# A change to a kernel

A Trainium2 kernel in raw Bass. Each change is traced through the code before it is run; then its result is given, and at the end why.

## The inputs

From the reference program:

~~~python
D_MODEL = 1024
BATCH = 1
SEQ = 512
DEPTH = 1
DEC_BATCH = 8
DEC_SEQ = 16
PAST_LEN = 512
CHUNK = 64
N_MEM = 256
EPS = 1e-6
GDN_HEADS = 4
GDN_DK = 128
GDN_DV = 128
GDN_CONV = 4
GDN_QK = GDN_HEADS * GDN_DK
GDN_V = GDN_HEADS * GDN_DV
GDN_CONV_DIM = 2 * GDN_QK + GDN_V
SC_DIM = 256
SC_GROUPS = 4
SC_CONV = 3
SB_HEADS = 4
SB_DH = 64
SB_W = SB_HEADS * SB_DH
SB_BLOCK = 128
D_MIX = GDN_V + SC_DIM + SB_W
IN_SIZES = (GDN_QK, GDN_QK, GDN_V, GDN_V, GDN_HEADS, GDN_HEADS,
            SC_DIM, SC_DIM, SC_DIM, SB_W, SB_W, SB_W)
D_IN = 2 * GDN_QK + 2 * GDN_V + 2 * GDN_HEADS + 3 * SC_DIM + 3 * SB_W
MEM_HEADS = 4
MEM_DH = 128
MEM_W = MEM_HEADS * MEM_DH
D_FF = 2816
FFN_CONV = 3
kernel_name = "hybrid_streaming_encoder_step"
F32 = jnp.float32
~~~

The reference program's inputs, by name, type and shape:

~~~text
x_prompt: float32 [1, 512, 1024]
x_sample: float32 [8, 16, 1024]
mem_prompt: float32 [1, 256, 1024]
state_gdn: float32 [1, 8, 4, 128, 128]
cache_gdn_conv: float32 [1, 8, 3, 1536]
cache_sc_conv: float32 [1, 8, 2, 256]
cache_sb_k: float32 [1, 8, 512, 4, 64]
cache_sb_v: float32 [1, 8, 512, 4, 64]
cache_mem_k: float32 [1, 8, 256, 4, 128]
cache_mem_v: float32 [1, 8, 256, 4, 128]
cache_ffn_conv: float32 [1, 8, 2, 2816]
norm_mix_g: float32 [1, 1024]
w_in: float32 [1, 1024, 3592]
gdn_conv_w: float32 [1, 4, 1536]
gdn_A_log: float32 [1, 4]
gdn_dt_bias: float32 [1, 4]
gdn_norm_g: float32 [1, 128]
sc_conv_w: float32 [1, 3, 256]
sc_norm_g: float32 [1, 256]
sb_norm_g: float32 [1, 256]
w_mix_out: float32 [1, 1024, 1024]
norm_mem_g: float32 [1, 1024]
mem_in_norm_g: float32 [1, 1024]
w_mq: float32 [1, 1024, 512]
w_mk: float32 [1, 1024, 512]
w_mv: float32 [1, 1024, 512]
mq_norm_g: float32 [1, 128]
mk_norm_g: float32 [1, 128]
w_mo: float32 [1, 512, 1024]
norm_ffn_g: float32 [1, 1024]
w_gate: float32 [1, 1024, 2816]
w_up: float32 [1, 1024, 2816]
ffn_conv_w: float32 [1, 3, 2816]
w_down: float32 [1, 2816, 1024]
~~~

## The kernel

This version passes the check below. Parts that the changes do not touch are left out, as marked.

~~~python
import concourse.bass as bass
from concourse import mybir
from contextlib import ExitStack
import math
F32 = mybir.dt.float32
F32R = mybir.dt.float32r
ALU = mybir.AluOpType
ACT = mybir.ActivationFunctionType
AX = mybir.AxisListType
P = 128
D_MODEL, SEQ, DEC_BATCH, DEC_SEQ, PAST_LEN = 1024, 512, 8, 16, 512
KD = D_MODEL // P
TOK = SEQ + DEC_BATCH * DEC_SEQ
PT = SEQ // P
NT = TOK // P
HALF = TOK // 2
N_MEM, EPS = 256, 1e-6
HEADS, DK = 4, 128
GDN_DIM = 3 * HEADS * DK
SC_DIM, SB_W, SB_DH = 256, 256, 64
# ... lines 21 to 29 left out
BLK = 2048
LEVELS = 7
# ... lines 32 to 43 left out
EARLY = 1152
ARENA = 16512
R0 = ARENA
R1 = R0 + NT * D_MODEL * 4
R2 = R1 + 2 * KD * TOK * 4
RF = R2 + 5 * BLK * 4
R3 = R2 + 6 * BLK * 4
CQ = R3 + 16 * TOK * 4
KT = CQ + 2 * TOK * 4
YB = KT + 2 * TOK * 4
TILE = 2048
# ... lines 55 to 61 left out
def hybrid_step(nc, A, O):
    ctx = ExitStack()
    with ctx:
        at_r5 = [R5]
        def at(name, shape, offset, dt=F32):
            return nc.alloc_sbuf_tensor_at(name, shape, dt, offset=offset)
        def keep(name, shape, dt=F32):
            n = 4
            for s in shape[1:]:
                n *= s
            t = at(name, shape, at_r5[0], dt)
            at_r5[0] += (n + 31) // 32 * 32
            return t
        def sem(name):
            return ctx.enter_context(nc.semaphore(name))
        def spread(ap, axis, shape):
            return ap.unsqueeze(axis).to_broadcast(shape)
        xres = at("xres", [P, NT, D_MODEL], R0)
        mhi = at("mhi", [P, KD, N_MEM], EARLY, F32R)
        memT = at("memT", [P, KD, N_MEM], RF)
        mlo = at("mlo", [P, KD, N_MEM], RF, F32R)
        scr = [at(f"scr{n}", [P, HEADS, P], R0 + 2048 * n) for n in range(10)]
        att_a = [at(f"att_a{n}", [P, 640], R0 + 5152 * n) for n in range(DEEP)]
        att_m = [at(f"att_m{n}", [P, 648], R0 + 5152 * n + 2560 if n < 3 else MEMV) for n in range(DEEP)]
# ... lines 86 to 89 left out
        SLOT = (EARLY, EARLY + 4096, EARLY + 8192, MEMV - 4096, RF, RF + 4096,
# ... lines 91 to 95 left out
        XT = [at(f"XT{n}", [P, HEADS, P], EARLY + TILE * n) for n in range(NT)]
        qkD = [at(f"qkD{n}", [P, HEADS, P], EARLY + TILE * (NT + n) if n < 2 else RF + TILE * (n - 2)) for n in range(NT)]
        LT = [at(f"LT{n}", [P, HEADS, P], R5 + TILE * n) for n in range(NT)]
        BT = TILE // 2
        XTb = [at(f"XTb{n}", [P, HEADS, BLOCK], R0 + TILE * (1, 1, 3, 3, 5)[n] + BT * (n % 2)) for n in range(NT)]
        Xb = [at(f"Xb{n}", [P, HEADS, BLOCK], MEMV - 4096 + BT * n if n < PT else R0 + TILE * 5 + BT) for n in range(NT)]
        lmb = [at(f"lmb{n}", [P, HEADS, BLOCK], MEMV + BT * n if n < PT else CQ + BT * (n - PT)) for n in range(LM_RING)]
        stS = at("stS", [P, DEC_BATCH, HEADS, P], R1 + 20480)
        stP = [at(f"stP{n}", [P, HEADS, P], R1 + 20480 + 16384 + 2048 * n) for n in range(2)]
        mkraw = [at(f"mkraw{n}", [P, 2, 512], R1 + 12288 + 4096 * n if n < 7 else EARLY) for n in range(DEC_BATCH)]
        kmT = [at(f"kmT{n}", [P, HEADS, N_MEM], EARLY + 4096 * n if n < 3 else R5 + 3328 + 4096 * (n - 3) if n < 5
                  else R1 + 4096 * (n - 5)) for n in range(DEC_BATCH)]
# ... lines 108 to 114 stand in the diff
        mxlo = at("mxlo", [P, KD, TOK], R1, F32R)
        sqA = [at(f"sqA{n}", [P, TOK], EARLY + 2560 * n if n < 4 else RF + 2560 * (n - 4) if n < 7 else SLOT[3]) for n in range(8)]
        sumrow = at("sumrow", [P, TOK], EARLY + 4 * 2560)
        qdiag = [at(f"qdiag{n}", [P, HEADS, P], EARLY + TILE * n) for n in range(2)]
# ... lines 119 to 126 left out
        cq = at("cq", [P, 2, TOK], CQ)
        cq_odd = [at(f"cq_odd{n}", [P, SEQ], o) for n, o in enumerate((R0 + 18016, R3 + 38912))]
# ... lines 129 to 132 left out
        xhi = at("xhi", [P, KD, TOK], R0, F32R)
        xlo = at("xlo", [P, KD, TOK], R3 + KD * TOK * 4, F32R)
        SQX = (0, 1, 2, 1)
        mrow = [at(f"mrow{n}", [P, D_MODEL], CQ + 4096 * n) for n in range(2)]
# ... lines 137 to 150 left out
        pz = [at(f"pz{n}", [P, HEADS, 2, P], RF + 2 * TILE * n) for n in range(2)]
        act = at("act", [P, FT, TOK], R3)
        half_block = KD // 2
        S_HI = [EARLY + 5120 * n for n in range(3)] + [R0 + 14848]
# ... lines 155 to 157 left out
        v1, v2, v3 = [at(f"v{n + 1}", [P, HALF], (RF + 3 * TILE, R0 + 12288, R0 + 13568)[n]) for n in range(3)]
        lead_hi, lead_lo = [at(f"lead_{n}", [P, LEAD, TOK], R0 + LEAD * TOK * 4 * i, F32R) for i, n in enumerate(("hi", "lo"))]
        first_hi, first_lo = [at(f"first_{n}", [P, FIRST, TOK], EARLY + FIRST * TOK * 4 * i, F32R) for i, n in enumerate(("hi", "lo"))]
        ckv = keep("ckv", [P, NT, 512])
        yc = keep("yc", [P, 2, TOK])
        scC = at("scC", [P, 2, TOK], at_r5[0] - 2 * TOK * 4)
        w8pad = at("w8pad", [P, KD, 32], MEMV)
        memkT = keep("memkT", [P, HEADS, N_MEM])
        assert at_r5[0] == MEMV
        memv = keep("memv", [P, 2, 512])
        at_cb = at_r5[0]
        cb = [keep(f"cb{n}", [P, 672]) for n in range(2)]
        LTb = [at(f"LTb{n}", [P, HEADS, BLOCK], at_cb + BT * n) for n in range(NT)]
        smp_v, smp_kb, smp_kd = [at(f"smp_{n}", [P, HEADS, P], o) for n, o in
                                 (("v", at_cb), ("kb", at_cb + 2688), ("kd", RF + 3 * TILE))]
        xn3 = [at(f"xn3{n}", [P, D_MODEL], at_r5[0] - 2 * 2688 - 4096 * (2 - n)) for n in range(2)]
# ... lines 174 to 179 stand in the diff
        same64 = keep("same64", [P, P])
        lmask = keep("lmask", [P, LEVELS, P])
        at_ones = at_r5[0] - (5 + LEVELS) * P * 4
        T_AT = {"gate": (R0, R0 + 6144), "up": (RF, at_ones)}
        traw = {n: at(f"traw_{n}", [P, 3, half_block, P], o[0]) for n, o in T_AT.items()}
        tlo = {n: at(f"tlo_{n}", [P, 3, half_block, P], o[0], F32R) for n, o in T_AT.items()}
        thi = {n: at(f"thi_{n}", [P, 3, half_block, P], o[1], F32R) for n, o in T_AT.items()}
        S_LO.append(at_r5[0])
        slo = [at(f"slo{n}", [P, half_block, HALF], o, F32R) for n, o in enumerate(S_LO)]
        sraw = [at(f"sraw{n}", [P, half_block, HALF], o) for n, o in enumerate(S_LO)]
        xq = {(0, 0): at("xq11", [P, half_block, HALF], RF), (0, 1): at("xq12", [P, half_block, HALF], at_ones),
              (1, 0): at("xq21", [P, half_block, HALF], R3 + 51200), (1, 1): at("xq22", [P, half_block, HALF], R3 + 46080)}
        bident = keep("bident", [P, BLOCK])
        newm = keep("newm", [P, 224])
        newi = keep("newi", [P, 224])
        own8 = keep("own8", [P, DEC_BATCH])
        add4 = keep("add4", [P, 8])
        lanes = keep("lanes", [P, LANES])
        epsc = keep("epsc", [P, 1])
        nA = keep("nA", [P, HEADS])
# ... lines 200 to 206 left out
        stat = keep("stat", [P, 3, 40])
        gains = keep("gains", [P, 2, KD])
        mstat = keep("mstat", [P, 4, NT, HEADS])
        qscale = keep("qscale", [P, 2, NT, HEADS])
        gba = keep("gba", [P, NT, 8])
        beta = keep("beta", [P, NT, HEADS])
        gdec = keep("gdec", [P, NT, HEADS])
        gtmp = keep("gtmp", [P, 4, NT, HEADS])
        gcs = keep("gcs", [P, NT, 4, HEADS])
# ... lines 216 to 221 stand in the diff
        etot = keep("etot", [P, NT, HEADS])
        etotS = keep("etotS", [P, HEADS, DEC_BATCH])
        cst = keep("cst", [P, 12, 27])
        scst = keep("scst", [P, 2, 18])
# ... lines 226 to 229 left out
        assert at_r5[0] <= 229344, at_r5[0]
        bank = [ctx.enter_context(nc.psum_tensor(f"bank{b}", [P, 512], F32)) for b in range(8)]
        bank_full = [sem(f"bank_full{b}") for b in range(8)]
        bank_free = [sem(f"bank_free{b}") for b in range(8)]
        w_loaded = [sem(f"w_loaded{n}") for n in range(3)]
        s = {n: sem(n) for n in (
# ... lines 236 to 242 stand in the diff
            "max_ready", "prob_ready", "om_hi", "qz_ready", "ffn_conv", "ffn_silu", "ahi_ready",
            "alo_ready", "out_sb", "out_mk", "out_mv", "out_rows", "out_frows", "out_pstate", "out_sstate",
            "quarters", "s_raw", "s_hi", "s_lo", *[f"t{n}_{k}" for n in ("raw", "hi", "lo") for k in ("gate", "up")],
            "rows_kept", "rows_back", "tap_ready", "out_y", "dve_chain", "act_chain", "pool_chain")}
        def flat(t):
            return t[:, :, :].rearrange("p a b -> p (a b)")
# ... lines 249 to 259 left out
        def last_level(i):
            return LEVELS - 2 if i < PT else SAMPLE_LEVELS - 1
# ... lines 262 to 265 left out
        def tri(i):
            return uptri if i < PT else up16
# ... lines 268 to 278 left out
        def filled(eng, key):
            b, n = use[key]
            eng.wait_ge(bank_full[b], n)
            return b
        def evacuated(eng, key):
            b, n = use[key]
# ... lines 285 to 287 left out
        def items_at(e):
            return [n if 0 <= n < NI else None for n in (e, e - 2, e - 3, e - 4)]
# ... lines 290 to 294 left out
        def passed(eng, key):
            kind, what = ends[key]
            if kind == "bank":
                filled(eng, what)
            else:
                eng.wait_ge(s["kstep"], what)
# ... lines 301 to 336 left out
        NI = 20
# ... lines 338 to 340 left out
        GN = (4, 5, 6, 7, 0, 1, 2, 3)
# ... lines 342 to 357 left out
        def _(pe):
# ... lines 359 to 368 left out
            def done(ins, key):
                ins.then_inc(bank_full[use[key][0]], 1)
# ... lines 371 to 432 left out
            def down(name, half, blks, left, tiles, ready=None, behind=lambda i: None, cut=lo_cut):
# ... lines 434 to 437 left out
                for i in blks:
                    cut(pe, i)
                    wh, wl = wv(whi, i), wv(wlo, i)
                    for kk in range(blocks[i][1]):
                        if ready:
                            ready(half, k)
                        hi, lo = left(half, k)
# ... lines 445 to 458 left out
            def rows_tiles(name, half, blks, left, ts):
# ... lines 460 to 462 left out
                for i in blks:
# ... lines 464 to 466 left out
                    for b, t in zip(bs, ts):
                        tt = slice(t * P, (t + 1) * P)
                        for kk in range(blocks[i][1]):
                            hi, lo = left(half, k + kk)
# ... lines 471 to 513 left out
            def turn_probs(n):
# ... lines 515 to 517 left out
                lo = 640 - nb * P
# ... lines 519 to 576 left out
            def ready_x(h, k):
# ... lines 578 to 589 left out
                if k == 7:
# ... lines 591 to 593 left out
                    for t in range(NT):
                        ins = T.transpose(bank[b][:, 8 * t:8 * t + 8], rx[0:8, t * P:(t + 1) * P], ident[0:8, 0:8])
# ... lines 596 to 603 left out
            for h in range(2):
                b = take(("gates", h))
# ... lines 606 to 610 left out
                done(ins, ("gates", h))
            def turn_gates():
                evacuated(pe, ("gates", 0))
                evacuated(pe, ("gates", 1))
                pe.wait_ge(s["add4_ready"], 1)
                b = take(("gates", 2))
                for t in range(NT):
                    ins = T.matmul(bank[b][:, 8 * t:8 * t + 8], gT[:, t * P:(t + 1) * P], add4[:, :], start=True, stop=True)
                done(ins, ("gates", 2))
            def turn_keys():
                for t in range(NT):
                    evacuated(pe, ("ck", 0, t))
                for hp in range(2):
                    for g, ts in enumerate(((0, 1, 2, 3), (4,))):
                        b = take(("kT", hp, g))
                        for j, t in enumerate(ts):
                            ins = T.transpose(bank[b][:, j * P:(j + 1) * P], ckv[:, t, hp * P:(hp + 1) * P], ident[:, :])
# ... lines 628 to 639 left out
            def norm_columns():
# ... lines 641 to 643 left out
                for t in range(NT):
                    ins = T.matmul(bank[b][:, 8 * t:8 * t + 8], sumrow[:, t * P:(t + 1) * P],
                                   ident[:, :].rearrange("p (g r) -> p g r", r=32)[:, :, 0:2], start=True, stop=True)
                done(ins, ("norms", 0))
            ring[0] = "woven"
            for u, (name, i, c, h) in enumerate(UNITS):
# ... lines 650 to 667 left out
                    turn_values(back)
                if valued is not None:
                    values(valued)
# ... lines 671 to 676 stand in the diff
                if i == PT:
                    T.matmul(bank[b][:, 8:8 + HEADS * DEC_BATCH], ones[:, :], flat(gown), start=True, stop=True)
                done(T.matmul(bank[b][:, 4:8], (ones if i < PT else same16)[:, :], gdec[:, i, :],
# ... lines 680 to 686 stand in the diff
                    b = take((name, i))
                    for h in range(HEADS):
                        ins = T.matmul(bank[b][:, h * P:(h + 1) * P], qkvz[:, 4 + h, tt], qkvz[:, f0 + h, tt],
                                       start=True, stop=True)
                    done(ins, (name, i))
# ... lines 692 to 698 stand in the diff
            decay_rows(0)
            for i in range(NT):
                if i > 0:
# ... lines 702 to 735 left out
            def turn_vk(i):
                tt = slice(i * P, (i + 1) * P)
                for name, f0 in (("Vt", 8), ("Kt", 4)):
                    b = take((name, i))
                    for h in range(HEADS):
                        ins = T.transpose(bank[b][:, h * P:(h + 1) * P], qkvz[:, f0 + h, tt], ident[:, :])
# ... lines 742 to 749 left out
            for i in range(PT):
                evacuated(pe, ("dX", LEVELS - 2, i))
                b = take(("X", LEVELS - 2, i))
                for h in range(HEADS):
                    ins = T.transpose(packed(b)[upper, h, :], XT[i][upper, h, upper], ident[upper, upper])
                done(ins, ("X", LEVELS - 2, i))
            turn_vk(0)
            for i in range(PT):
                evacuated(pe, ("X", LEVELS - 2, i))
                b = take(("Y", LEVELS - 1, i))
                for h in range(HEADS):
                    ins = T.matmul(packed(b)[lower, h, :], LT[i][upper, h, lower], Xb[i][upper, h, :], start=True, stop=True)
                done(ins, ("Y", LEVELS - 1, i))
            for i in range(PT):
                evacuated(pe, ("Y", LEVELS - 1, i))
                b = take(("dX", LEVELS - 1, i))
                for h in range(HEADS):
                    ins = T.matmul(packed(b)[upper, h, :], Xb[i][lower, h, :], XT[i][lower, h, lower], start=True, stop=True)
                done(ins, ("dX", LEVELS - 1, i))
            def w_part(i):
                evacuated(pe, ("dX", (LEVELS if i < PT else SAMPLE_LEVELS) - 1, i))
# ... lines 771 to 1087 left out
        def _(sp):
# ... lines 1089 to 1202 left out
            for i in range(B_DN[0][0] + 2, NB):
                load_w(i)
                if i == B_DN[0][0] + 2:
                    passed(sp, ("dn", 0, LEAD - 1))
# ... lines 1207 to 1218 left out
        def _(pool):
# ... lines 1220 to 1228 left out
            G.memset(ones[:, :], 1.0).then_inc(s["ones_ready"], 1)
            link(G.memset(ident[:, :], 0.0))
            sel(out=ident[:, :], in_=ident[:, :], compare_op=ALU.not_equal, fill=1.0, base=0, pattern=[[-1, P]],
                channel_multiplier=1).then_inc(s["ident_ready"], 1)
            def cut_lo(i):
                pool.wait_ge(s["w_hi_ready"], i + 1)
                G.tensor_tensor(wv(wlo, i), wv(wraw, i), wv(whi, i).bitcast(F32), ALU.subtract)\
# ... lines 1236 to 1238 left out
            link(G.tensor_tensor(add4[:, :], ident[:, 0:8], ident[:, 32:40], ALU.add))
            link(G.tensor_tensor(add4[:, :], add4[:, :], ident[:, 64:72], ALU.add))
            G.tensor_tensor(add4[:, :], add4[:, :], ident[:, 96:104], ALU.add).then_inc(s["add4_ready"], 1)
# ... lines 1242 to 1256 left out
            sel(out=uptri[:, :], in_=ones[:, :], compare_op=ALU.is_ge, fill=0.0, base=0, pattern=[[1, P]],
# ... lines 1258 to 1266 left out
            link(sel(out=s64, in_=s64, compare_op=ALU.is_ge, fill=0.0, base=0, pattern=[[-64, 2], [0, 64]],
                     channel_multiplier=1))
            link(sel(out=s64, in_=s64, compare_op=ALU.is_ge, fill=0.0, base=63, pattern=[[64, 2], [0, 64]],
                     channel_multiplier=-1))
            sel(out=own8[:, :], in_=own8[:, :], compare_op=ALU.is_ge, fill=0.0, base=DEC_SEQ - 1,
                pattern=[[DEC_SEQ, DEC_BATCH]], channel_multiplier=-1)
            link(G.memset(pick[:, :], 0.0))
            G.memset(pick[:, 32:33], 1.0)
            G.tensor_copy(lmask[:, 0, :], ident[:, :])
            for l in range(1, LEVELS):
                m = 1 << l
# ... lines 1278 to 1283 left out
            for l in range(LEVELS):
                up = lmask[:, l + 1, :] if l < LEVELS - 1 else uptri[:, :]
                link(G.tensor_tensor(lmask[:, l, :], up, lmask[:, l, :], ALU.subtract))
            link(G.tensor_copy(lmask[lower, 0:LEVELS - 1, upper], lmask[lower, 0:LEVELS - 1, lower]))
            link(G.tensor_copy(bident[upper, :], ident[upper, upper]))
            link(G.tensor_copy(bident[lower, :], ident[lower, lower]))
            link(G.tensor_tensor(newi[:, 0:P], same16[:, :], up16[:, :], ALU.subtract))
            for q in range(1, 8):
                link(G.tensor_tensor(newi[:, 0:16], newi[:, 0:16], newi[:, 16 * q:16 * q + 16], ALU.add))
            link(G.tensor_copy(newm[0:64, 96:112], newi[0:64, 0:16]))
            link(G.tensor_copy(newm[64:P, 112:128], newi[64:P, 0:16]))
            G.tensor_scalar(newi[:, :], newm[:, :], -1.0, 1.0, ALU.mult, ALU.add).then_inc(s["consts"], 1)
            past = [n for n in range(NI) if not is_sample(n)]
# ... lines 1297 to 1302 left out
            def decays(i):
                pool.wait_ge(s["dt_ready"], i + 1)
                if i >= 2:
                    pool.wait_ge(s["lt_ready"], i - 1)
                G.tensor_tensor(scr[8 + i % 2][:, :, :], scr[4 + i % 2][:, :, :],
                                spread(tri(i)[:, :], 1, [P, HEADS, P]), ALU.mult).then_inc(s["dtu_ready"], 1)
            def level_mask(n):
                l, i = LM_ORDER[n]
                if n >= LM_RING:
                    filled(pool, ("Y",) + LM_ORDER[n - LM_RING])
                G.tensor_tensor(lmb[n % LM_RING][:, :, :], LTb[i][:, :, :], spread(lmask[:, l, upper], 1, [P, HEADS, BLOCK]),
                                ALU.mult).then_inc(s["lm_ready"], 1)
# ... lines 1315 to 1324 stand in the diff
            for i in range(NT):
                if i + 1 < NT:
                    decays(i + 1)
                pool.wait_ge(s["lb_ready"], i + 1)
                link(G.tensor_tensor(XTb[i][:, :, :], LTb[i][:, :, :], spread(lmask[:, 0, upper], 1, [P, HEADS, BLOCK]), ALU.mult))
                G.tensor_tensor(XTb[i][:, :, :], spread(bident[:, :], 1, [P, HEADS, BLOCK]), XTb[i][:, :, :], ALU.subtract)\
# ... lines 1331 to 1341 left out
            passed(pool, B_SB)
# ... lines 1343 to 1347 left out
            for h in range(HEADS):
                if h >= 2:
                    filled(pool, ("dSs", h - 2, 1))
                G.tensor_tensor(vmask[h % 2][:, :, :], spread(smp_vn[:, h, :], 1, [P, DEC_BATCH, P]),
                                spread(own8[:, :], 2, [P, DEC_BATCH, P]), ALU.mult).then_inc(s["vm_ready"], 1)
            for n, f in enumerate(GN):
# ... lines 1354 to 1356 left out
                G.tensor_tensor(mxlo[:, f, :], mixed(f), mxhi[:, f, :].bitcast(F32), ALU.subtract)\
                    .then_inc(s["ylo_ready"], 1)
            passed(pool, B_MV[1])
# ... lines 1360 to 1365 left out
            for k in range(2):
                G.tensor_tensor(xq[0, k][:, :, :], quarter(hhi, 0, k).bitcast(F32), quarter(hlo, 0, k).bitcast(F32), ALU.add)\
                    .then_inc(s["quarters"], 1)
            def weight_sums(kind, j):
                i, t = gu_block(kind, j), traw[kind]
                pool.wait_ge(w_loaded[i % 3], 16 * (i // 3 + 1))
                passed(pool, gu_block(kind, j - 1))
                w = wv(wraw, i)
                G.tensor_tensor(t[:, 0], corner(w, 0, 1), corner(w, 0, 0), ALU.subtract)
                G.tensor_tensor(corner(w, 0, 1), corner(w, 1, 1), corner(w, 0, 1), ALU.subtract).then_inc(s["traw_" + kind], 1)
                pool.wait_ge(s["traw_" + kind], 2 * seventh(kind, j) - 1)
                link(G.tensor_tensor(t[:, 1], corner(w, 1, 1), t[:, 0], ALU.subtract))
                G.tensor_tensor(t[:, 2], corner(w, 1, 0), t[:, 1], ALU.subtract).then_inc(s["traw_" + kind], 1)
# ... lines 1379 to 1383 left out
        def _(act_e):
# ... lines 1385 to 1391 left out
            def cut_hi(i):
# ... lines 1393 to 1395 left out
                elif i >= 2:
                    passed(e, i - 2)
# ... lines 1398 to 1404 left out
            def rstd(col, n=1, width=D_MODEL, sem="rstd_ready"):
                link(V(stat[:, 1, col:col + n], stat[:, 0, col:col + n], ACT.Ln, bias=epsc[:, :], scale=1.0 / width))
                V(stat[:, 2, col:col + n], stat[:, 1, col:col + n], ACT.Exp, scale=-0.5).then_inc(s[sem], 1)
# ... lines 1408 to 1415 left out
            def token_hi(p):
                e.wait_ge(s[f"x_loaded{p}"], 16)
                for k in (2 * p, 2 * p + 1):
                    V(xhi[:, k, :], xT[:, k, :], ACT.Copy, scale=gains[:, 0, k:k + 1]).then_inc(s["xhi_ready"], 1)
# ... lines 1420 to 1440 left out
            V(rx[:, :], rx[:, :], ACT.Exp, scale=-0.5).then_inc(s["rx_ready"], 1)
# ... lines 1442 to 1447 left out
            for t in range(NT):
                b = filled(e, ("ck", 0, t))
                V(ckv[:, t, :], bank[b][:, :], ACT.Copy, scale=rcol[:, t:t + 1]).then_inc(bank_free[b], 1)
# ... lines 1451 to 1476 left out
            scale = SB_DH ** -0.5
            def sb_in(n):
# ... lines 1479 to 1486 left out
                for g, (c0, c1) in enumerate(((640 - w, 640),) if kind == "p" else ((0, 512), (512, 640))):
# ... lines 1488 to 1490 left out
                    V(att_m[n % DEEP][:, c0:c1], z, ACT.Sigmoid, scale=-scale).then_inc(bank_free[b], 1)
# ... lines 1492 to 1497 left out
            def to_sbuf_half(dst, key, h):
                b = filled(e, key)
# ... lines 1500 to 1533 left out
            def values_out(n):
                x = SB_ITEMS[n][1]
                if x >= 2:
                    passed(e, ("av", n - 2))
                b = filled(e, ("ov", n))
                V(ovs[x % 2][:, :], bank[b][:, 0:P], ACT.Copy).then_inc(bank_free[b], 1)
            for u, (name, i, c, h) in enumerate(UNITS):
                if c == 0 and h == 0:
                    cut_hi(i + 1)
                key, ct = (name, c, h), (u - 8) // 2
# ... lines 1544 to 1548 left out
                if name == "sC":
                    to_sbuf_half(scC[:, c, :], key, h)
                elif name != "sx":
# ... lines 1552 to 1555 left out
                    conv_half(ct, key, h)
# ... lines 1557 to 1575 left out
            e.preload_act_table_set(LN_EXP)
            def decay_source(i):
# ... lines 1578 to 1587 stand in the diff
            link(V(gtmp[:, 1], gtmp[:, 3], ACT.Abs))
            link(V(gtmp[:, 1], gtmp[:, 1], ACT.Exp, scale=-1.0))
            V(gtmp[:, 1], gtmp[:, 1], ACT.Ln, bias=ones[:, 0:1])
            V(nA[:, :], alog[:, :], ACT.Exp).then_inc(s["gates_act"], 1)
            b = filled(e, ("norms", 0))
            V(lnr[:, :, :, :].rearrange("p t h e -> p (t h e)"), bank[b][:, 0:8 * NT], ACT.Ln, bias=epsc[:, :]).then_inc(bank_free[b], 1)
            z_out(1)
            e.wait_ge(s["gates"], 1)
            filled(e, ("z", NI - 1, 0))
# ... lines 1597 to 1603 stand in the diff
                for g in range(2):
                    ins = V(LTb[i][half64(g), :, :], LT[i][half64(g), :, half64(g)], ACT.Copy)
                ins.then_inc(s["lb_ready"], 1)
            for i in range(NT):
# ... lines 1608 to 1614 left out
                ins.then_inc(s["small_exp"], 1)
                e.wait_ge(s["dif_ready"], i + 1)
                V(scr[4 + i % 2][:, :, :], scr[4 + i % 2][:, :, :], ACT.Exp).then_inc(s["dt_ready"], 1)
                if i >= 2:
                    e.wait_ge(s["lt_ready"], i - 1)
                b = filled(e, ("grow", i))
                V(scr[6 + i % 2][:, :, :], quad(b), ACT.Exp).then_inc(bank_free[b], 1)
                if i + 2 < NT:
                    decay_source(i + 2)
# ... lines 1624 to 1629 stand in the diff
            blocks_out(PT)
            for l, i in LM_ORDER:
                b = filled(e, ("Y", l, i))
# ... lines 1633 to 1640 left out
            for i in range(PT):
                b = filled(e, ("X", LEVELS - 2, i))
                V(Xb[i][upper, :, :], packed(b)[upper, :, :], ACT.Copy).then_inc(bank_free[b], 1)
            for i in range(PT):
                b = filled(e, ("Y", LEVELS - 1, i))
                V(Xb[i][lower, :, :], packed(b)[lower, :, :], ACT.Copy, scale=-1.0).then_inc(bank_free[b], 1)
# ... lines 1647 to 1650 left out
            def w_part(i):
                b = filled(e, ("wT", i))
                if i < PT:
                    ins = V(scr[6 + i % 2][:, :, :], quad(b), ACT.Copy, scale=-1.0)
                else:
                    for n in range(2):
                        ins = V(apart(apart_w[:, n, :, :], n), apart(quad(b), n), ACT.Copy, scale=-1.0)
# ... lines 1658 to 1664 left out
            def group_rms(n):
                if n >= 2:
                    e.wait_ge(s["y_ready"], n - 1)
                for h in range(2):
                    b = filled(e, ("gn", n, h))
                    V(rG[n % 2][:, h * HALF:(h + 1) * HALF], bank[b][:, 0:HALF], ACT.Ln, bias=epsc[:, :],
                      scale=1.0 / (DK if GN[n] < 4 else SB_DH)).then_inc(bank_free[b], 1)
                evacuated(e, ("gn", n, 1))
                V(rG[n % 2][:, :], rG[n % 2][:, :], ACT.Exp, scale=-0.5).then_inc(s["rf_ready"], 1)
# ... lines 1674 to 1749 left out
            V(qscale[:, 1], qscale[:, 0], ACT.Exp, scale=-0.5).then_inc(s["qroot_ready"], 1)
# ... lines 1751 to 1817 left out
            def first_tap(ct):
# ... lines 1819 to 1825 left out
                V(out[:, SEQ:TOK].rearrange("p (b t) -> p b t", b=DEC_BATCH), conv_s(t)[:, :, first:first + DEC_SEQ],
                  ACT.Copy, scale=w).then_inc(s["tap_ready"], 1)
# ... lines 1828 to 1881 left out
        def _(dve):
# ... lines 1883 to 1908 left out
            def hidden_lo(k):
                dve.wait_ge(s["hhi_ready"], k + 1)
                V.tensor_tensor(hlo[:, k, :], xT[:, k, :], hhi[:, k, :].bitcast(F32), ALU.subtract).then_inc(s["hlo_ready"], 1)
            def token_lo(k):
                dve.wait_ge(s["xhi_ready"], k + 1)
                V.scalar_tensor_tensor(out=xlo[:, k, :], in0=xT[:, k, :], scalar=gains[:, 0, k:k + 1],
                                       in1=xhi[:, k, :].bitcast(F32), op0=ALU.mult, op1=ALU.subtract).then_inc(s["xlo_ready"], 1)
# ... lines 1916 to 1968 left out
            def conv(t, out, w, taps, state, npads, taken=None):
# ... lines 1970 to 1978 left out
                for k in range(1 if taken else 0, taps):
# ... lines 1980 to 1983 left out
                    else:
                        V.scalar_tensor_tensor(out=out[:, 0:SEQ], in0=a, scalar=w[:, k:k + 1], in1=out[:, 0:SEQ],
                                               op0=ALU.mult, op1=ALU.add)
                        ins = V.scalar_tensor_tensor(out=os, in0=bb, scalar=w[:, k:k + 1], in1=os,
                                                     op0=ALU.mult, op1=ALU.add)
# ... lines 1989 to 2026 left out
            def weights(n):
# ... lines 2028 to 2042 left out
                link(V.tensor_tensor_scan(mr, mr, ones[:, 0:1].to_broadcast([P, w]), 1.0, ALU.mult, ALU.mult))
                V.tensor_tensor(a[:, 640 - w:640], a[:, 640 - w:640], m[:, 641 - w:641], ALU.mult)\
                    .then_inc(s["A_ready"], 1)
            def beta_decay():
                dve.wait_ge(s["gates_act"], 2)
                link(V.tensor_scalar(gtmp[:, 0], gtmp[:, 0], 1.0, None, ALU.add))
                V.reciprocal(beta[:, :, :], gtmp[:, 0])
                link(V.tensor_scalar(gtmp[:, 2], gtmp[:, 3], 0.0, None, ALU.max))
                link(V.tensor_tensor(gtmp[:, 2], gtmp[:, 2], gtmp[:, 1], ALU.add))
                link(V.scalar_tensor_tensor(out=gdec[:, :, :], in0=gtmp[:, 2], scalar=-1.0,
                                            in1=spread(nA[:, :], 1, [P, NT, HEADS]), op0=ALU.mult, op1=ALU.mult))
                V.tensor_tensor(gown[:, :, :], spread(gdec[:, PT, :], 2, [P, HEADS, DEC_BATCH]),
                                spread(own8[:, :], 1, [P, HEADS, DEC_BATCH]), ALU.mult).then_inc(s["gates"], 1)
            def log_norms():
                evacuated(dve, ("norms", 0))
                link(V.tensor_tensor(ratio[:, :, :], lnr[:, :, :, 1], lnr[:, :, :, 0], ALU.subtract))
                V.tensor_scalar(lnr[:, :, :, 0], lnr[:, :, :, 0], -0.5, -0.5 * math.log(DK), ALU.mult, ALU.add)
# ... lines 2060 to 2066 stand in the diff
                    cut_lo(i + 1)
                if u == 1:
                    b = filled(dve, ("gates", 2))
                    V.tensor_copy(flat(gba), bank[b][:, 0:8 * NT]).then_inc(bank_free[b], 1)
                    evacuated(dve, ("gates", 2))
                    V.tensor_tensor(gtmp[:, 3], gba[:, :, 4:8], spread(dtb[:, :], 1, [P, NT, HEADS]), ALU.add)\
                        .then_inc(s["gates_act"], 1)
# ... lines 2074 to 2077 left out
                if u in EVENT_AT and EVENT_AT[u] < NI:
# ... lines 2079 to 2083 left out
            beta_decay()
            log_norms()
# ... lines 2086 to 2093 stand in the diff
                b = filled(dve, ("gcol", i))
                link(V.tensor_tensor(gcs[:, i, 0, :], bank[b][:, 0:4], lnr[:, i, :, 1], ALU.subtract))
                V.tensor_tensor(gcs[:, i, 3, :], bank[b][:, 0:4], lnr[:, i, :, 1], ALU.add)
                V.tensor_tensor(gcs[:, i, 2, :], bank[b][:, 4:8], gcs[:, i, 0, :], ALU.subtract)
                if i < PT:
                    ins = V.tensor_copy(gcs[:, i, 1, :], bank[b][:, 4:8])
                else:
                    ins = V.tensor_copy(flat(etotS), bank[b][:, 8:8 + HEADS * DEC_BATCH])
                ins.then_inc(bank_free[b], 1)
                b = filled(dve, ("grow", i))
                if i >= 2:
                    dve.wait_ge(s["dtu_ready"], i - 1)
                for h in range(HEADS):
                    ins = V.tensor_scalar(scr[4 + i % 2][:, h, :], bank[b][:, h * P:(h + 1) * P], gcs[:, i, 0, h:h + 1], RMAX,
                                          ALU.subtract, ALU.min)
                ins.then_inc(s["dif_ready"], 1)
            def turn_blocks(i, first=True):
                if first:
                    dve.wait_ge(s["xt0_ready"], i + 1)
                V.transpose(flat(Xb[i]), flat(XTb[i])).then_inc(s["xb_ready"], 1)
# ... lines 2114 to 2119 stand in the diff
                V.tensor_tensor(bege[:, i, :], bege[:, i, :], beta[:, i, :], ALU.mult)
                dve.wait_ge(s["dtu_ready"], i + 1)
                d = scr[8 + i % 2][:, :, :]
# ... lines 2123 to 2129 left out
                b = filled(dve, ("brow", i))
                V.tensor_tensor(LT[i][:, :, :], LT[i][:, :, :], quad(b), ALU.mult).then_inc(bank_free[b], 1)
                evacuated(dve, ("grow", i))
# ... lines 2133 to 2138 left out
            def vk_part(i):
# ... lines 2140 to 2143 left out
                V.tensor_tensor(slots[0][:, :, :], quad(b), spread(beta[:, i, :], 2, [P, HEADS, P]), ALU.mult)\
                    .then_inc(bank_free[b], 1)
                b = filled(dve, ("Kt", i))
                V.tensor_tensor(slots[1][:, :, :], quad(b), spread(bege[:, i, :], 2, [P, HEADS, P]), ALU.mult)\
                    .then_inc(s["kd_ready"], 1)
                V.tensor_tensor(slots[2][:, :, :], quad(b), spread(kdec[:, i, :], 2, [P, HEADS, P]), ALU.mult)\
                    .then_inc(bank_free[b], 1)
            gate_yb(0, 0)
            for n, (l, i) in enumerate(LM_ORDER):
# ... lines 2153 to 2159 left out
                if l < last_level(i):
                    V.tensor_tensor(XTb[i][:, :, :], XTb[i][:, :, :], packed(b), ALU.subtract).then_inc(bank_free[b], 1)
# ... lines 2162 to 2165 left out
                for g in range(2):
                    ins = V.tensor_tensor(XT[i][half64(g), :, half64(g)], XTb[i][half64(g), :, :], packed(b)[half64(g), :, :],
                                          ALU.subtract)
# ... lines 2169 to 2172 left out
            for i in range(PT):
                b = filled(dve, ("dX", LEVELS - 1, i))
# ... lines 2175 to 2188 left out
            def sample_state(h):
                for g in range(2):
                    b = filled(dve, ("dSs", h, g))
                    for j in range(4):
                        bt = 4 * g + j
                        ins = V.scalar_tensor_tensor(out=stS[:, bt, h, :], in0=stS[:, bt, h, :], scalar=etotS[:, h, bt:bt + 1],
                                                     in1=bank[b][:, j * P:(j + 1) * P], op0=ALU.mult, op1=ALU.add)
# ... lines 2196 to 2233 left out
            def add_res(name, half, t):
                b = filled(dve, (name, half, t))
                c = slice(512 * half, 512 * half + 512)
                V.tensor_tensor(xres[:, t, c], xres[:, t, c], bank[b][:, :], ALU.add).then_inc(bank_free[b], 1)
# ... lines 2238 to 2299 left out
            def om_part(i):
# ... lines 2301 to 2303 left out
                V.tensor_tensor(omlo[:, :, c], quad(b), omhi[:, :, c].bitcast(F32), ALU.subtract).then_inc(bank_free[b], 1)
# ... lines 2305 to 2360 left out
            def act_lo(n):
                half, k = divmod(n, FT)
                dve.wait_ge(s["ahi_ready"], n + 1)
                hi, lo = act_slots(n)
                V.tensor_tensor(lo, act[:, k, :], hi.bitcast(F32), ALU.subtract).then_inc(s["alo_ready"], 1)
            def token_sums():
# ... lines 2367 to 2379 left out
                V.tensor_tensor(raw[3], x(0, 1), raw[1], ALU.subtract).then_inc(s["s_raw"], 4)
# ... lines 2381 to 2385 left out
            def weight_sums(kind, j):
# ... lines 2387 to 2393 left out
                V.tensor_tensor(corner(w, 0, 1), corner(w, 1, 1), corner(w, 0, 1), ALU.subtract).then_inc(s["traw_" + kind], 1)
                dve.wait_ge(s["traw_" + kind], 2 * seventh(kind, j) - 1)
                link(V.tensor_tensor(t[:, 1], corner(w, 1, 1), t[:, 0], ALU.subtract))
                V.tensor_tensor(t[:, 2], corner(w, 1, 0), t[:, 1], ALU.subtract).then_inc(s["traw_" + kind], 1)
# ... lines 2398 to 2562 left out
~~~

## The check

Each version is built for the chip and then run in the instruction-level simulator with its race detector on. The run must end, and the outputs must be finite and agree with the reference within bounds. A version can fail by a data race, a semaphore race, a deadlock, NaN or inf, wrong values, a read of memory that it has not written, or a refusal by the build. The simulator fills memory that was never written with NaN and refuses most reads of bytes that still belong to an earlier tile.

## Change 1, to the kernel above

~~~diff
--- before.py
+++ after.py
@@ -108,7 +108,10 @@
         vmask = [at(f"vmask{n}", [P, DEC_BATCH, P], R5 + 4096 * n) for n in range(2)]
         apart_q, apart_w = [at("apart_q", [P, 2, HEADS, P], R1), at("apart_w", [P, 2, HEADS, P], R1 + 2 * TILE)]
         smp_vn, smp_o = [at(f"smp{n}", [P, HEADS, P], R1 + TILE * (4 + n)) for n in range(2)]
-        rsrc = [[at(f"rsrc{n}{m}", [P, HEADS, P], CQ + TILE * (2 * n + m)) for m in range(2)] for n in range(2)]
+        rhi = [[at(f"rhi{n}{m}", [P, HEADS, P], CQ + TILE * (2 * n + m), F32R) for m in range(2)] for n in range(2)]
+        RLO = ((CQ + 4 * TILE, R0), (RF + 3 * TILE, R0 + 2 * TILE))
+        rlo = [[at(f"rlo{n}{m}", [P, HEADS, P], RLO[n][m], F32R) for m in range(2)] for n in range(2)]
+        rraw = [at(f"rraw{n}", [P, HEADS, P], RLO[n][0]) for n in range(2)]
         sqG = [at(f"sqG{n}", [P, TOK], CQ + TOK * 4 * n) for n in range(2)]
         rG = [at(f"rG{n}", [P, TOK], KT + TOK * 4 * n) for n in range(2)]
         mxhi = at("mxhi", [P, KD, TOK], R3 + 4 * TOK * 4, F32R)
@@ -174,6 +177,7 @@
         junk3 = at("junk3", [P, D_MODEL], at_r5[0] - 2 * 2688)
         ident = keep("ident", [P, P])
         ones = keep("ones", [P, P])
+        ones_r = at("ones_r", [P, P], at_r5[0] - P * 4, F32R)
         uptri = keep("uptri", [P, P])
         up16 = keep("up16", [P, P])
         same16 = keep("same16", [P, P])
@@ -216,6 +220,7 @@
         lnr = keep("lnr", [P, NT, HEADS, 2])
         pick = keep("pick", [P, 64])
         ratio = keep("ratio", [P, NT, HEADS])
+        ratio_hi, ratio_lo = [keep(f"ratio_{n}", [P, NT, HEADS], F32R) for n in ("hi", "lo")]
         gown = keep("gown", [P, HEADS, DEC_BATCH])
         kdec = keep("kdec", [P, NT, HEADS])
         bege = keep("bege", [P, NT, HEADS])
@@ -236,7 +241,7 @@
             "eps_ready", "ident_ready", "consts", "small_loaded", "gains_loaded", "w_first", "w_first_lo", *[f"x_loaded{n}" for n in range(X_PARTS)], "ones_ready", "xhi_ready", "xlo_ready", "sqx_ready", "sqs_ready", "rx_ready",
             "hf_ready", "hhi_ready", "hlo_ready", "mrow_loaded", "memT_loaded", "mem_hi", "mem_lo", "mk_rstd", "pz_ready", "rstd_ready", "xn_ready", "h_hi_ready",
             "w_hi_ready", "w_lo_ready", "w_lo_dve", "w8_ready", "add4_ready", "kstep", "conv_done", "cq_zeros", "sig_ready", "silu_done", "sq_ready",
-            "l2_ready", "ratio_act", "ratio_ready", "decay_row", "decay_src", "beta_src", "gates", "gates_act", "dif_ready", "dt_ready", "dtu_ready", "small_exp",
+            "l2_ready", "ratio_act", "ratio_sum", "ratio_hi", "ratio_ready", "decay_row", "decay_sum", "decay_hi", "decay_src", "beta_src", "gates", "gates_act", "dif_ready", "dt_ready", "dtu_ready", "small_exp",
             "lt_ready", "xt0_ready", "xb_ready", "xt_zero", "lb_ready", "lm_ready", "kd_ready", *[f"v_cache_loaded{n}" for n in range(DEC_BATCH)],
             *[f"k_cache_loaded{n}" for n in range(DEC_BATCH)], "yb_ready", "apart_zero", "apart_ready", "A_ready", "q_blocks", "past_ready", "st_loaded", "vm_ready", "sqf_ready", "rf_ready", "y_ready",
             "yhi_ready", "ylo_ready", "xres_loaded", "gm_loaded", "f_loaded", "qroot_ready", "qscale_ready",
@@ -671,6 +676,9 @@
                 if scored is not None:
                     scores(scored)
             ring[0] = "gdn"
+            def row_sums(b, i, m, key):
+                T.matmul(bank[b][:, :], ones_r[:, :], flat(rhi[i % 2][m]), start=True, stop=False)
+                done(T.matmul(bank[b][:, :], ones_r[:, :], flat(rlo[i % 2][m]), start=False, stop=True), key)
             def decay_rows(i):
                 b = take(("gcol", i))
                 T.matmul(bank[b][:, 0:4], (uptri if i < PT else up16)[:, :], gdec[:, i, :], start=True, stop=True)
@@ -680,7 +688,7 @@
                               start=True, stop=True), ("gcol", i))
                 pe.wait_ge(s["decay_src"], i + 1)
                 b = take(("grow", i))
-                done(T.matmul(bank[b][:, :], ones[:, :], flat(rsrc[i % 2][0]), start=True, stop=True), ("grow", i))
+                row_sums(b, i, 0, ("grow", i))
             def key_products(i):
                 tt = slice(i * P, (i + 1) * P)
                 for name, f0 in (("kk", 4), ("qk", 0)):
@@ -692,7 +700,7 @@
             def beta_rows(i):
                 pe.wait_ge(s["beta_src"], i + 1)
                 b = take(("brow", i))
-                done(T.matmul(bank[b][:, :], ones[:, :], flat(rsrc[i % 2][1]), start=True, stop=True), ("brow", i))
+                row_sums(b, i, 1, ("brow", i))
             for n in range(4):
                 fill()
             pe.wait_ge(s["gates"], 1)
@@ -1315,10 +1323,13 @@
             def beta_source(i):
                 if i >= 2:
                     filled(pool, ("brow", i - 2))
-                G.tensor_tensor(rsrc[i % 2][1][:, :, :], spread(ident[:, :], 1, [P, HEADS, P]),
-                                spread(ratio[:, i, :], 2, [P, HEADS, P]), ALU.mult).then_inc(s["beta_src"], 1)
+                for out, r in ((rhi, ratio_hi), (rlo, ratio_lo)):
+                    ins = G.tensor_tensor(out[i % 2][1][:, :, :], spread(ident[:, :], 1, [P, HEADS, P]),
+                                          spread(r[:, i, :].bitcast(F32), 2, [P, HEADS, P]), ALU.mult)
+                ins.then_inc(s["beta_src"], 1)
             pool.wait_ge(s["ratio_ready"], 1)
             filled(pool, ("z", NI - 1, 0))
+            passed(pool, ("av", NI - 1))
             beta_source(0)
             beta_source(1)
             decays(0)
@@ -1578,10 +1589,13 @@
                 if i >= 2:
                     filled(e, ("grow", i - 2))
                 for h in range(HEADS):
-                    V(rsrc[i % 2][0][:, h, :], tri(i)[:, :], ACT.Copy, scale=gdec[:, i, h:h + 1])
+                    V(rraw[i % 2][:, h, :], tri(i)[:, :], ACT.Copy, scale=gdec[:, i, h:h + 1])
                 for h in range(HEADS):
                     ins = V(qdiag[i % 2][:, h, :], ident[:, :], ACT.Copy, scale=lnr[:, i, h, 0:1])
                 ins.then_inc(s["decay_row"], 1)
+            def decay_hi(i):
+                e.wait_ge(s["decay_sum"], i + 1)
+                V(rhi[i % 2][0][:, :, :], rraw[i % 2][:, :, :], ACT.Copy).then_inc(s["decay_hi"], 1)
             evacuated(e, ("gates", 2))
             e.wait_ge(s["gates_act"], 1)
             V(gtmp[:, 0], gba[:, :, 0:4], ACT.Exp, scale=-1.0)
@@ -1597,7 +1611,11 @@
             e.wait_ge(s["l2_ready"], 1)
             decay_source(0)
             V(ratio[:, :, :], ratio[:, :, :], ACT.Exp, scale=-0.5).then_inc(s["ratio_act"], 1)
+            decay_hi(0)
+            e.wait_ge(s["ratio_sum"], 1)
+            V(ratio_hi[:, :, :], ratio[:, :, :], ACT.Copy).then_inc(s["ratio_hi"], 1)
             decay_source(1)
+            decay_hi(1)
             z_out(2)
             def blocks_out(i):
                 e.wait_ge(s["lt_ready"], i + 1)
@@ -1624,6 +1642,8 @@
                 z_out(3 + i)
                 if i >= 1:
                     blocks_out(i - 1)
+                if i + 2 < NT:
+                    decay_hi(i + 2)
                 if i == 3:
                     cut_hi(B_SB)
             cut_hi(B_OUT[0][0])
@@ -2060,7 +2080,11 @@
                 V.tensor_scalar(lnr[:, :, :, 1], lnr[:, :, :, 1], -0.5, None, ALU.mult).then_inc(s["l2_ready"], 1)
             def query_norm(i):
                 dve.wait_ge(s["decay_row"], i + 1)
-                V.tensor_tensor(rsrc[i % 2][0][:, :, :], rsrc[i % 2][0][:, :, :], qdiag[i % 2][:, :, :], ALU.add)                    .then_inc(s["decay_src"], 1)
+                V.tensor_tensor(rraw[i % 2][:, :, :], rraw[i % 2][:, :, :], qdiag[i % 2][:, :, :], ALU.add).then_inc(s["decay_sum"], 1)
+            def decay_lo(i):
+                dve.wait_ge(s["decay_hi"], i + 1)
+                V.tensor_tensor(rlo[i % 2][0][:, :, :], rraw[i % 2][:, :, :], rhi[i % 2][0][:, :, :].bitcast(F32), ALU.subtract)\
+                    .then_inc(s["decay_src"], 1)
             for u, (name, i, c, h) in enumerate(UNITS):
                 ct = (u - 8) // 2
                 if c == 0 and h == 0:
@@ -2086,8 +2110,13 @@
             query_norm(0)
             dve.wait_ge(s["ratio_act"], 1)
             V.scalar_tensor_tensor(out=ratio[:, :, :], in0=ratio[:, :, :], scalar=DK ** 0.5, in1=beta[:, :, :],
-                                   op0=ALU.mult, op1=ALU.mult).then_inc(s["ratio_ready"], 1)
+                                   op0=ALU.mult, op1=ALU.mult).then_inc(s["ratio_sum"], 1)
+            decay_lo(0)
+            dve.wait_ge(s["ratio_hi"], 1)
+            V.tensor_tensor(ratio_lo[:, :, :], ratio[:, :, :], ratio_hi[:, :, :].bitcast(F32), ALU.subtract)\
+                .then_inc(s["ratio_ready"], 1)
             query_norm(1)
+            decay_lo(1)
             dve.wait_ge(s["out_sb"], 64)
             passed(dve, ("av", NI - 1))
             def decay_part(i):
@@ -2114,6 +2143,8 @@
             decay_part(0)
             for i in range(NT):
                 tt = slice(i * P, (i + 1) * P)
+                if 2 <= i + 1 < NT:
+                    decay_lo(i + 1)
                 if i + 1 < NT:
                     decay_part(i + 1)
                 dve.wait_ge(s["small_exp"], i + 1)
~~~

### Trace

1. Hunks in order.
 - `rsrc` is replaced by `rhi` (F32R, same CQ bytes), `rlo` (F32R) and `rraw` (F32, on `rlo[n][0]`). The new bytes are CQ+8192, R0, RF+6144 and R0+4096.
 - `ones_r` is an F32R name laid on `ones`.
 - `ratio_hi` and `ratio_lo` are kept, F32R.
 - New semaphores: `ratio_sum`, `ratio_hi`, `decay_sum`, `decay_hi`.
 - PE: `row_sums` issues two matmuls into the grow or brow bank, in place of one.
 - Pool: `beta_source` writes two products, and a new `passed(pool, ("av", NI - 1))` precedes it.
 - ACT: `decay_source` writes `rraw`; `decay_hi` and the `ratio_hi` copy are new, at 0, 1 and i+2.
 - DVE: `query_norm` works in `rraw`; `decay_lo` and `ratio_lo` are new; `decay_lo(i + 1)` stands before `decay_part(i + 1)`.

2. Shapes and banks. `flat(rhi[..][m])` is [128, 512] F32R, and `bank[b][:, :]` is 512 fp32, one whole bank of 2 KiB. The first matmul has `start=True, stop=False`, the second `start=False, stop=True`. Both write all 128 partitions and the same columns. The PSUM page of the Trainium skill says that the first clears the bank's bits and the second then adds where they are set. No other matmul stands between them. Only the second carries the `done` increment, and MATMULs complete in program order, so the count per key stays 1.

3. Numbers. `rhi` is the rounded value, and `rlo` is `rraw` minus `rhi`, rounded. The ones are exact in any format. The sum keeps both parts in fp32 accumulation. For beta, `ident` times `ratio_hi` or `ratio_lo` gives either zero or the already rounded value, so the F32R store loses nothing. Wrong values are not expected here.

4. Prologue waits. ACT: `decay_source(0)` gives `decay_row`=1, the Exp gives `ratio_act`=1, then `decay_hi(0)` waits `decay_sum`≥1. DVE: `query_norm(0)` waits `decay_row`≥1 and gives `decay_sum`=1; after `ratio_act` it gives `ratio_sum`=1; then `decay_lo(0)` waits `decay_hi`≥1. ACT gives that, waits `ratio_sum`≥1 and gives `ratio_hi`=1. DVE then gives `ratio_ready`=1 and runs `query_norm(1)`, needing `decay_row`=2 from `decay_source(1)`, which stands directly after the ratio copy. `decay_hi(1)` waits `decay_sum`≥2, and `decay_lo(1)` waits `decay_hi`≥2. No cycle is formed.

5. Ordering of `ratio`. DVE reads its own `ratio` result for `ratio_lo` with no `link`. Is it stale? It waits `ratio_hi`≥1, which ACT raises only after `ratio_sum`≥1, and that increment sits on the DVE write. The chain closes it. Pool reads both halves after `ratio_ready`; the hi half is ordered through the same DVE wait.

6. Loop, first trip. ACT trip 0: `decay_source(2)` after `filled` grow 0, `z_out(3)`, then `decay_hi(2)` waits `decay_sum`≥3. That needs `query_norm(2)`, whose call is in left-out DVE lines. The old code needed that call before grow 2, with `decay_row`≥3 already raised. DVE trip 1 runs `decay_lo(2)`, waiting `decay_hi`≥3, before `decay_part(2)`. Does ACT trip 0 need anything later than DVE trip 0? It needs `dif_ready`≥1 and grow 0, both early. No cycle is visible.

7. Middle and last trips. ACT trip 2: `blocks_out(1)` waits `lt_ready`≥2, from DVE trip 1. Then `decay_hi(4)` waits `decay_sum`≥5. DVE trip 3 runs `decay_lo(4)` with `decay_hi`≥5, after trips 0 to 2 have released everything that ACT needs. At DVE i=4 the guard `2 <= i + 1 < NT` is false, and ACT's guard i+2<5 ends at i=2. Counts agree at five each. A dependence that is new: `decay_src` for i+2 now follows ACT's `z_out(3 + i)`. PE would block if the z fill came after `decay_rows(i + 2)`. Four fills precede the loop, but the loop's PE lines are left out, so this stays open with a favourable look.

8. Reuse of `rraw`, `rlo` and `rhi`. `decay_lo` writes over `rraw` in place, after `decay_hi` says that ACT has read it; output and first input cover identical bytes in the same order. `decay_source(i + 2)` waits `filled` grow i, raised by the second matmul, so both matmuls have read their operands. `decay_hi(i + 2)` follows on the same queue. Pool's writes for i+2 wait `filled` brow i likewise.

9. New bytes. CQ+8192..10240 lies in the KT region, which ends at CQ+10240; scores read the keys there, and ACT waits `("z", NI - 1, 0)`. R0 and R0+4096 are `scr[0]` and `scr[2]`, and also attention buffers of slots 0 and 1; Pool now waits av NI-1. `XTb` lies at R0+2048, +6144 and +10240, clear of both. RF+6144..8192 is clear of `qkD[2..4]`, which end at RF+6144. `smp_kd` takes it much later.

10. RF+6144 also lies in `SLOT`'s RF+4096 entry. ACT writes `rraw[1]` in `decay_source(1)` having waited z NI-1; no printed ACT line waits for av NI-1. Could a value product still read that slot? The slot-to-item assignment is left out. Both the norms fill and `l2_ready` (after DVE's UNITS loop) stand before it, so much attention work is over. A possible race remains, not shown by a printed line.

11. Operand legality. PE reads F32R on both sides of each matmul. `rhi` and `rlo` are written through F32R names by ACT, DVE and Pool. `ones_r` has no writer under its own name: its bytes come from `G.memset(ones[:, :], 1.0)` as F32. The bytes are 1.0 and written long before `gates`, so no NaN arises. Whether the build demands an F32R producer for such an operand is something that the Trainium skill does not say. 1.0 needs no rounding. This is the riskiest question for a build refusal. Pool touches SBUF only.

12. Space. Growth is 2 × 96 = 192 bytes against the 229344 limit; the total cannot be formed from the printed lines.

13. Weighing. The handshakes count out, and the reuse waits close. The riskiest new access is Pool's write to `rlo[0][1]` at R0, closed by `passed(pool, ("av", NI - 1))`. Left open are the `ones_r` alias at build, ahead of the `RF+6144` slot. The forecast is a pass, with a build refusal the leading alternative.

Verdict before the run: it passes the check (chance of passing: 62 in 100).

### Result

The version read memory that it had not written, or went out of bounds.

~~~text
RuntimeError: Attempt to read data for sbuf tensor ones_r_267 (id: 224) accessed memory that's potentially conflicting with
  - ones_266 (line 67, 
~~~

## Trying a fix

The message, cut after "line 67,", refuses a read through ones_r because its bytes belong to ones. The change lays ones_r at at_r5[0] - P * 4, exactly over ones. Those bytes are written only by G.memset(ones[:, :], 1.0); row_sums then reads them as ones_r, which has no writer. Step 11 saw the missing writer but feared only the build. ones_r needs bytes of its own while PE reads it, and an F32R write ordered before that. The bytes of newi serve without growth: its 0/1 mask likely serves only the attention, finished at ("av", NI - 1). The aliases rraw and rlo do not repeat the slip: each is written under its own name before it is read.

~~~diff
--- before.py
+++ after.py
@@ -178,5 +178,4 @@
         ident = keep("ident", [P, P])
         ones = keep("ones", [P, P])
-        ones_r = at("ones_r", [P, P], at_r5[0] - P * 4, F32R)
         uptri = keep("uptri", [P, P])
         up16 = keep("up16", [P, P])
@@ -197,4 +196,5 @@
         newm = keep("newm", [P, 224])
         newi = keep("newi", [P, 224])
+        ones_r = at("ones_r", [P, P], at_r5[0] - 224 * 4, F32R)
         own8 = keep("own8", [P, DEC_BATCH])
         add4 = keep("add4", [P, 8])
@@ -249,5 +249,5 @@
             "alo_ready", "out_sb", "out_mk", "out_mv", "out_rows", "out_frows", "out_pstate", "out_sstate",
             "quarters", "s_raw", "s_hi", "s_lo", *[f"t{n}_{k}" for n in ("raw", "hi", "lo") for k in ("gate", "up")],
-            "rows_kept", "rows_back", "tap_ready", "out_y", "dve_chain", "act_chain", "pool_chain")}
+            "rows_kept", "rows_back", "tap_ready", "out_y", "ones_r_ready", "dve_chain", "act_chain", "pool_chain")}
         def flat(t):
             return t[:, :, :].rearrange("p a b -> p (a b)")
@@ -678,4 +678,5 @@
             ring[0] = "gdn"
             def row_sums(b, i, m, key):
+                pe.wait_ge(s["ones_r_ready"], 1)
                 T.matmul(bank[b][:, :], ones_r[:, :], flat(rhi[i % 2][m]), start=True, stop=False)
                 done(T.matmul(bank[b][:, :], ones_r[:, :], flat(rlo[i % 2][m]), start=False, stop=True), key)
@@ -1328,7 +1329,8 @@
                                           spread(r[:, i, :].bitcast(F32), 2, [P, HEADS, P]), ALU.mult)
                 ins.then_inc(s["beta_src"], 1)
+            passed(pool, ("av", NI - 1))
+            G.tensor_tensor(ones_r[:, :], ones[:, :], ones[:, :], ALU.mult).then_inc(s["ones_r_ready"], 1)
             pool.wait_ge(s["ratio_ready"], 1)
             filled(pool, ("z", NI - 1, 0))
-            passed(pool, ("av", NI - 1))
             beta_source(0)
             beta_source(1)
~~~

Pool writes ones_r in F32R under its own name, and row_sums waits for it, so the refused read is gone. The 512 bytes fit in newi's 896, and the kept total does not grow. New risks are a left-out use of newi after the attention, a value product that PE issues only after decay_rows(0), which would deadlock, and one more semaphore. A fault in the new handshakes may also have been hidden. A pass is likelier than not. Chance of passing: 70 in 100.

The patched version passed the check.

The run confirms that `ones_r`, written under its own name, can be read; it was not run on a chip. The patch removes the refused read, but by the code PE multiplies by 1.0 both before and after it, so it answers the check and does not mend a wrong value. It also adds an order: `row_sums` for grow 0 now waits for Pool, which waits for `("av", NI - 1)` before it writes over the bytes of `newi`. "Those bytes are written only by" the memset is too strong: `thi["up"]` and `xq[0, 1]` start at `at_ones`, the start of `ones`. The lifetime of `newi` was guessed from left-out lines.

## Why change 1 failed

The deciding rule comes from the check's text: most reads of bytes that still belong to an earlier tile are refused, whatever they hold. Before the change PE read these bytes as `ones`, the name under which the memset had written them, so no question of ownership arose.

By the code, the aliased bytes were 1.0, written long before, and PE reads an address. The printed objection is the checker's, about the name; the failing version was not run on a chip.

The trace in hindsight. Step 11 went wrong. It found that "`ones_r` has no writer under its own name", then judged by contents: "The bytes are 1.0 and written long before `gates`, so no NaN arises." It kept the doubt only as a possible build refusal over an F32R producer, and step 13 repeated that. The check's sentence about bytes that still belong to an earlier tile was never applied, though it decides the case without any rule on F32R.

The recounts hold: 2 × 96 = 192 bytes of growth in step 12, and KT ending at CQ+10240 in step 9. The patched version adds no kept bytes to that. The possible race of step 10, `rraw[1]` at RF+6144, is untouched in the patched version, whose run raised no race. Likely an earlier order protects it: `sqA[6]`, at RF+5120 to RF+7680, already covers that address.

To carry over. When a change lays a second typed name over a buffer and reads through it, find a write under that same name as the last one on those bytes before the first read; for most reads, correct bytes written under the old name do not satisfy this simulator.
